# A change to a kernel

A Trainium2 kernel in Tile. Each change is traced through the code before it is run; then its result is given, and at the end why.

## The inputs

From the reference program:

~~~python
D_MODEL = 1024
BATCH = 1
SEQ = 512
DEPTH = 2
HEAD_DIM = 128
N_MEM_TOK = 256
MEM_HEADS = 4
MEM_W = MEM_HEADS * HEAD_DIM
A_GROUPS = ((128, 1), (512, 4), (2048, 16))
N_A_GROUPS = len(A_GROUPS)
A_HEADS = 8
A_W = A_HEADS * HEAD_DIM
B_Q_HEADS = 8
B_KV_HEADS = 2
B_GROUP = B_Q_HEADS // B_KV_HEADS
B_W = B_Q_HEADS * HEAD_DIM
B_KV_W = B_KV_HEADS * HEAD_DIM
MIX_W = A_W
BRANCH_W = MIX_W + MEM_W
IN_A = 3 * N_A_GROUPS * A_W + MEM_W + BRANCH_W
IN_B = B_W + 2 * B_KV_W + MEM_W + BRANCH_W
ROPE_THETA = 500000.0
ROT_DIM_A = HEAD_DIM // 4
AXIAL_THETA = 10000.0
GRID_W = 64
Q_BLOCK = 128
EPS = 1e-6
N_A = (DEPTH + 1) // 2
N_B = DEPTH // 2
kernel_name = 'hybrid_dilated_axial_gqa_encoder'
_drawn_inputs = setup_inputs
def setup_inputs(seed: int = 0) -> dict:
    key = jax.random.key(seed)
    ks = jax.random.split(key, 16)
    nrm = jax.random.normal
    f32 = jnp.float32
    return {
        'x': nrm(ks[0], (BATCH, SEQ, D_MODEL), f32),
        'mem': nrm(ks[1], (BATCH, N_MEM_TOK, D_MODEL), f32),
        'norm_g': 1.0 + 0.01 * nrm(ks[2], (DEPTH, D_MODEL), f32),
        'mem_norm_g': 1.0 + 0.01 * nrm(ks[3], (DEPTH, D_MODEL), f32),
        'w_mem_kv': nrm(ks[4], (DEPTH, D_MODEL, 2 * MEM_W), f32) * D_MODEL ** -0.5,
        'mem_qn_g': 1.0 + 0.01 * nrm(ks[5], (DEPTH, HEAD_DIM), f32),
        'mem_kn_g': 1.0 + 0.01 * nrm(ks[6], (DEPTH, HEAD_DIM), f32),
        'w_out': nrm(ks[7], (DEPTH, BRANCH_W, D_MODEL), f32) * BRANCH_W ** -0.5,
        'w_in_a': nrm(ks[8], (N_A, D_MODEL, IN_A), f32) * D_MODEL ** -0.5,
        'qn_a': 1.0 + 0.01 * nrm(ks[9], (N_A, N_A_GROUPS, HEAD_DIM), f32),
        'kn_a': 1.0 + 0.01 * nrm(ks[10], (N_A, N_A_GROUPS, HEAD_DIM), f32),
        'w_in_b': nrm(ks[11], (N_B, D_MODEL, IN_B), f32) * D_MODEL ** -0.5,
        'qn_b': 1.0 + 0.01 * nrm(ks[12], (N_B, HEAD_DIM), f32),
        'kn_b': 1.0 + 0.01 * nrm(ks[13], (N_B, HEAD_DIM), f32),
    }
def setup_inputs(seed=0):
    import zlib
    import numpy as np
    out = dict(_drawn_inputs(seed))
    spreads = {}
    factors = {'norm_g': 8.0,
     'mem_norm_g': 8.0,
     'mem_qn_g': 8.0,
     'mem_kn_g': 8.0,
     'qn_a': 8.0,
     'kn_a': 8.0,
     'qn_b': 8.0,
     'kn_b': 8.0}
    for name, (base, spread) in spreads.items():
        noise = np.random.default_rng([zlib.crc32(name.encode()), seed]).standard_normal(out[name].shape)
        drawn = base * np.exp(spread * noise) if base else spread * noise
        out[name] = __import__('jax').numpy.asarray(drawn.astype(out[name].dtype))
    for name, factor in factors.items():
        out[name] = (out[name] * factor).astype(out[name].dtype)
    return out
~~~

## The kernel

This version passes the check below. Parts that the changes do not touch are left out, as marked.

~~~python
import math
from contextlib import ExitStack
import numpy as np
import concourse.bass as bass
import concourse.tile as tile
from concourse import mybir
from concourse._compat import with_exitstack
F32 = mybir.dt.float32
F32R = mybir.dt.float32r
AF = mybir.ActivationFunctionType
ALU = mybir.AluOpType
AX = mybir.AxisListType
PSUM = bass.MemoryType.PSUM
DRAM = bass.MemoryType.DRAM
D, S, NM = 1024, 512, 256
EPS = 1e-6
QS = 128 ** -0.5
TCKW = {}
NBIG, NM4, NS2, SCRATCH = 7, 23, 14, 2048
RING, LEAD = 4, 2
# ... lines 21 to 26 stand in the diff
Y = [3, 2, 2, 2, 3, 2, 2, 1, 1, 1]
A_ORDER = "01234567mab"
PLAN = ["W2"] + ["T2"] * 2 + ["W1", "W2s"] + ["W2" if c.isdigit() else "W1" for c in A_ORDER[1:]] + ["W2"] + ["O1"] * 2 + ["T2b"] * 2 + ["W1bs"] + ["W1b"] * 6 + ["W2b"] + ["O1"] * 2
SEQ = [1, 2, 0] + list(range(3, len(PLAN)))
T1_DMA = 17
KEEP = {"T2": 8, "T2b": 6, "O1": 6, "W1": 9, "W2": 10, "W2s": 9, "W1bs": 9, "W1b": 7, "W2b": 9}
class Driver:
    def __init__(self):
        self.slot = 0
        self.urgent = []
        self.bulk = []
        self.after = []
        self.first = []
        self.banks = []
    def release(self, gen, delay):
        self.banks.append([self.slot + delay, gen])
    def free(self):
        due = [t for t in self.banks if t[0] <= self.slot + 1]
        self.banks = [t for t in self.banks if t[0] > self.slot + 1]
        for _, gen in due:
            try:
                self.urgent.append([self.slot + 1 + max(1, next(gen)), gen])
            except StopIteration:
                pass
    def spawn(self, gen, delay=0):
        self.urgent.append([self.slot + delay, gen])
    def later(self, gen, delay=0):
        self.bulk.append([self.slot + delay, gen])
    def late(self, f):
        self.after.append(f)
    def soon(self, f):
        self.first.append(f)
    def _begin(self):
        first, self.first = self.first, []
        for f in first:
# ... lines 62 to 80 left out
        self.after = []
# ... lines 82 to 88 left out
        self.after = []
    def drain(self):
        while self.urgent or self.bulk or self.first or self.banks:
# ... lines 92 to 94 left out
def trunk_kernel(ctx: ExitStack, tc: tile.TileContext, x, mem, wall, norm_g, mem_norm_g, gcol,
                 qn_a, kn_a, qn_b, kn_b, ident_d, mask_d, tab_a, tab_b, out):
    nc = tc.nc
    V, A, G, T = nc.vector, nc.scalar, nc.gpsimd, nc.tensor
    pool = ctx.enter_context(tc.tile_pool(name="pool", bufs=1))
    small = ctx.enter_context(tc.tile_pool(name="small", bufs=8))
# ... lines 101 to 103 left out
    drv = Driver()
    def big(dt=F32, name="big"):
        return pool.tile([128, 2048], dt, tag="big", name=name, bufs=NBIG)
    def m4(dt=F32, name="m4"):
        return pool.tile([128, 1024], dt, tag="m4", name=name, bufs=NM4)
    def s2(dt=F32, name="s2"):
        return pool.tile([128, 512], dt, tag="s2", name=name, bufs=NS2)
    def pj(name="pj"):
        return psum.tile([128, 512], F32, tag="pj", name=name, bufs=4)
    def at(name="at"):
        return psum.tile([128, 512], F32, tag="at", name=name, bufs=4)
    def sm(n, name):
        return small.tile([128, n], F32, tag="sm%d" % n, name=name)
    def split(hi, lo, src, act=True):
        if act:
            A.copy(hi, src)
        else:
            V.tensor_copy(hi, src)
        V.tensor_tensor(lo, src, hi.bitcast(F32), ALU.subtract)
    def mm3(o, lh, ll, rh, rl, start, stop):
        T.matmul(o, lh, rh, start=start, stop=False, skip_group_check=True)
        T.matmul(o, lh, rl, start=False, stop=False, skip_group_check=True)
        T.matmul(o, ll, rh, start=False, stop=stop, skip_group_check=True)
    def mm_early(o, a, b, c, d, start):
        T.matmul(o, a, b, start=start, stop=False, skip_group_check=True)
        T.matmul(o, c, d, start=False, stop=False, skip_group_check=True)
    def mm_late(o, a, b, stop):
        T.matmul(o, a, b, start=False, stop=stop, skip_group_check=True)
    ORDER = ("21", "11", "T1", "T2", "22", "T3", "T4")
    LOADS = (("21", "21"), ("11", "11"), ("T1", "12"), ("T2", "22"), ("22", "22"), ("T3", "12"))
    GROUPS = {"T2": (2, 2), "T2b": (2, 2), "O1": (1, 4)}
    def pieces(kind):
        return 2 * GROUPS[kind][0] if kind in GROUPS else 4 if kind in ("W1", "W1b", "W1bs") else 8
    class Weights:
        def __init__(self):
# ... lines 139 to 141 left out
            for c in SEQ:
                kind, d = PLAN[c], sum(pieces(k) for k in PLAN[:c])
                base = len(self.items)
                if kind in GROUPS:
                    units, nb = GROUPS[kind]
# ... lines 147 to 155 left out
                else:
                    n = 1 if kind in ("W1", "W1b", "W1bs") else 2
                    at = {k: d + i * n for i, k in enumerate(("21", "11", "12", "22"))}
# ... lines 159 to 181 left out
        def dma(self, most=9):
            while self.allocs and self.live < KEEP[self.allocs[0][2]] and most:
                most -= 1
                key, d, _ = self.allocs.pop(0)
                self.live += 1
                self.tile[key] = m4(name="wl")
                self.load_at[key] = self.g
                if key[1][0] != "T":
                    self.at[key] = self.g
                nc.sync.dma_start(self.tile[key], wall[d])
        def ripe(self, at, key, force, n=None):
            return key in at and (force or self.g - at[key] >= (LEAD if n is None else n))
        def sum(self, force=False, want=None):
            for n, (key, d) in enumerate(self.sums[:8]):
# ... lines 196 to 198 left out
                if k == "T1" and c >= T1_DMA:
                    if not self.ripe(self.load_at, key, force):
                        continue
                    G.dma_start(self.tile[key], wall[d], accum_op=ALU.add)
                elif k == "T1":
                    if not (self.ripe(self.load_at, key, force) and self.ripe(self.at, (c, "11", x), force)):
                        continue
                    V.tensor_tensor(self.tile[key], self.tile[key], self.tile[c, "11", x], ALU.add)
                    self.use((c, "11", x))
                elif k == "T2":
                    if not (self.ripe(self.load_at, key, force) and self.ripe(self.at, (c, "T1", x), force, 1 if c < T1_DMA else None)):
                        continue
                    G.dma_start(self.tile[key], self.tile[c, "T1", x], accum_op=ALU.add)
                    self.use((c, "T1", x))
                elif k == "T3":
                    if not self.ripe(self.load_at, key, force):
                        continue
                    G.dma_start(self.tile[key], wall[d], accum_op=ALU.add)
                else:
                    if not (self.ripe(self.lo_at, (c, "21", x), force, 1) and self.ripe(self.at, (c, "T2", x), force)):
                        continue
                    self.tile[key] = self.tile[c, "21", x]
                    G.dma_start(self.tile[key], self.tile[c, "T2", x], accum_op=ALU.add)
                    self.use((c, "T2", x))
                self.at[key] = self.g
# ... lines 224 to 226 left out
        def hi(self, force=False):
            i = self.n_hi
            if i >= len(self.items) or not self.ripe(self.at, self.items[i], force, 1 if self.items[i][1] == "T1" and self.items[i][0] < T1_DMA else None):
# ... lines 230 to 235 left out
            A.copy(wh, self.tile[self.items[i]])
            self.hi_at.append(self.g)
            self.op.append((wh, wo))
            return True
        def lo(self):
            i = self.n_lo
            self.n_lo += 1
            wh, wo = self.op[i]
            key = self.items[i]
            V.tensor_tensor(wo, self.tile[key], wh.bitcast(F32), ALU.subtract)
            self.lo_at[key] = self.g
            self.use(key)
        def ready(self, n):
            while self.n_lo < n:
                if self.n_hi == self.n_lo:
                    key = self.items[self.n_hi]
                    if key not in self.at:
                        self.dma()
                    while key not in self.at:
                        assert self.sum(True, key) or self.sum(True), (self.g, key)
                    assert self.hi(True), (self.g, key)
                self.lo()
        def advance(self):
            self.g += 1
            for _ in range(2):
                if self.n_lo < self.n_hi and self.hi_at[self.n_lo] < self.g:
                    self.lo()
            self.sum()
            if self.hi():
                self.hi()
            self.dma()
            if self.g + 1 < len(self.need):
                self.ready(self.need[self.g + 1])
        def take(self):
            assert self.n_lo > self.taken, (self.g, self.taken)
# ... lines 271 to 277 stand in the diff
            for h, l in (W.take(), W.take()):
                w += [(h[:, k * 512:(k + 1) * 512], l[:, k * 512:(k + 1) * 512]) for k in range(2)]
# ... lines 280 to 287 stand in the diff
                    drv.release(evac(b, ps[b]), 2)
                W.advance()
                drv.tick()
    n_half = [0]
    PRODUCTS = (("12", 0, True), ("11", 1, True), ("S1", 0, True), ("S2", 1, False), ("S4", 0, False), ("S3", 1, False), ("22", 0, True))
    def s_chunk(n, act, ev, tokens=True, pre=None, half=False, soon=False):
        units, per = n // 256, 1024 // n
        bank, snap = [None, None], {}
        def keep(name, u, b):
            t = snap[name, u] = s2(name="sn")
            A.copy(t, b)
# ... lines 299 to 303 left out
        def diff(u):
            if (u, "22") not in snap:
                c = snap[u, "22"] = snap["s5", u]
                V.tensor_tensor(c, c, snap["s3", u], ALU.subtract)
        def add(q, name, u, b):
# ... lines 309 to 311 left out
            V.tensor_tensor(t, b, t, ALU.subtract if q == "12" else ALU.add)
            yield 1
            yield from ev(q, u, t)
        after = ((keep, "z"), (add, "11", "z"), (keep, "s5"), (keep, "s2"), (add, "12", "s2"), (keep, "s3"), (add, "21", "s3"))
        for i, (a, s, fresh) in enumerate(PRODUCTS):
            while a not in act:
                drv.tick()
            if fresh:
                bank[s] = [pj() for _ in range(units)]
            for x in range(units):
                wh, wo = [t.rearrange("p (k c) -> p k c", c=n) for t in W.take()]
                ah, al = act[a][:, 0], act[a][:, 1]
                def regions():
                    for b in range(2):
                        o = bank[s][b] if units == 2 else bank[s][0][:, b * 256:(b + 1) * 256]
                        for k in range(per):
                            yield b, k, x * per + k, slice(b * 128, (b + 1) * 128), o
                for b, k, kk, bs, o in regions():
                    if half and b and k == per // 2:
                        n_half[0] += 1
                        if n_half[0] % half == 0:
                            drv.half()
                    st = fresh and kk == 0 and (units == 2 or b == 0)
# ... lines 335 to 343 left out
                drv.free()
                W.advance()
                if x == units - 1:
                    f, *arg = after[i]
                    for u in range(units):
                        d = 2 if f is keep else 2 + u + (units == 1 and i == 6 and not soon)
                        drv.release(f(*arg, u, bank[s][u]), d)
                drv.tick()
    def rstd_of(ss, n):
        r = sm(n, "rstd")
        e = sm(n, "mse")
        G.tensor_scalar(e, ss, EPS, None, ALU.add)
        G.tensor_tensor(r, e, half[:, 0:n], ALU.pow)
        return r
    ident = pool.tile([128, 128], F32, name="ident")
    gc = pool.tile([128, 10], F32, name="gc")
    gk = pool.tile([128, 3], F32, name="gk")
    tabs = pool.tile([128, 2048], F32, tag="tabs", name="tabs", bufs=1)
# ... lines 362 to 367 stand in the diff
    A.activation(small.tile([128, 1], F32, tag="sm1", name="warm"), half[:, 0:1], AF.Exp)
    class Act:
        def __init__(self, n):
            per = 1024 // n
            self.tiles = [[m4(F32R, "act").rearrange("p (k t) -> p k t", k=per) for _ in range(8 // per)] for _ in range(2)]
            self.part = [[t[:, k] for t in ts for k in range(per)] for ts in self.tiles]
            self.per = per
        def block(self, part, j, cs):
            return self.tiles[part][4 * j // self.per][:, 4 * j % self.per:4 * j % self.per + 4, cs]
    def norm_1(xb, both=False):
        ss = sm(2, "ss")
        for j in range(2):
            jk = s2(name="sq")
            if both and j:
                V.tensor_tensor_reduce(jk, xb[j], xb[j], 1.0 / 1024.0, 0.0, ALU.mult, ALU.add, ss[:, j:j + 1])
            else:
                A.activation(jk, xb[j], AF.Square, scale=1.0 / 32.0, accum_out=ss[:, j:j + 1])
        r, e = sm(1, "rstd"), sm(1, "mse")
        G.tensor_tensor(e, ss[:, 0:1], ss[:, 1:2], ALU.add)
        return rstd_of(e, 1)
    def norm_2(xb, r, row, js=(0, 1)):
        for j in js:
            V.scalar_tensor_tensor(xb[j], xb[j], r, row[j], ALU.mult, ALU.mult)
    def turn4(src, hi, lo, mid=None):
        p = at("xT")
        for k in range(4):
            T.transpose(p[:, k * 128:(k + 1) * 128], src[:, k * 128:(k + 1) * 128], ident)
        p = p.rearrange("p (k t) -> p k t", k=4)
        if mid:
            mid()
        if hi is not None:
            split(hi, lo, p)
        return p
    def norm_3(xb, dst, c0, j):
        cs = slice(c0, c0 + 128)
        turn4(xb[j], dst.block(0, j, cs), dst.block(1, j, cs))
# ... lines 404 to 418 stand in the diff
        full[k, c] = s2(name="f" + k).rearrange("p (k t) -> p k t", k=4)
        return full[k, c]
    def slot(H, k, c):
        if c == 0:
            part[k] = big(F32R, "h" + k).rearrange("p (a k t) -> p a k t", a=2, k=4)
        else:
            H[k] = part[k]
        cs = slice(c * 128, (c + 1) * 128)
        return part[k][:, 0, :, cs], part[k][:, 1, :, cs]
    def first_t(H, top, c):
        ps = [(k, turn4(top[j], *slot(H, k, c))) for k, j in (("12", 1), ("11", 0))]
        for k, p in ps:
            A.copy(whole(k, c), p)
    def diffs_t(H, low, c):
        f22 = whole("22", c)
        A.copy(f22, turn4(low[1], None, None))
        p = turn4(low[0], None, None)
        yield 1
        s1, s3 = whole("S1", c), whole("S3", c)
        V.tensor_tensor(s1, p, f22, ALU.subtract)
        V.tensor_tensor(s3, full["11", c], p, ALU.subtract)
        split(*slot(H, "S1", c), s1)
    def rest_t(H, c, ds):
        def put(k, f):
            hi, lo = slot(H, k, c)
            A.copy(hi, f)
            drv.late(lambda: V.tensor_tensor(lo, f, hi.bitcast(F32), ALU.subtract))
        s1, s2_, s4, s3, f22 = [full.pop((k, c)) for k in ("S1", "11", "12", "S3", "22")]
        V.tensor_tensor(s2_, s1, s2_, ALU.subtract)
        V.tensor_tensor(s4, s4, s2_, ALU.add)
        put("S2", s2_)
        yield ds[0]
        put("S4", s4)
        yield ds[1]
        put("S3", s3)
# ... lines 454 to 464 stand in the diff
        V.tensor_tensor(xn[:, 0:n], p.rearrange("p (a b) -> p a b", a=4)[:, 0:n],
                        r[:, 0:n, None].to_broadcast([128, n, 128]), ALU.mult)
        return xn
    def transpose4(xn, n=4):
        p = at("qT")
        for j in range(n):
            T.transpose(p[:, j * 128:(j + 1) * 128], xn[:, j, :], ident)
        return p.rearrange("p (a b) -> p a b", a=4)
    gq_m = [gc[:, 6 + i:7 + i] for i in range(2)]
    gk_m = [gc[:, 8 + i:9 + i] for i in range(2)]
    def halves(t):
        return [t[:, 0:512], t[:, 512:1024]]
    def row_load(name, src):
        t = m4(name="row")
        nc.sync.dma_start(t, src.to_broadcast([128, D]))
# ... lines 480 to 519 stand in the diff
                cs = slice(b * 128, (b + 1) * 128)
                yield from put_norm(q, gk_m[layer], kt_[0][:, :, cs], kt_[1][:, :, cs])
# ... lines 522 to 531 stand in the diff
        last = max(k for k, _, _ in stages)
        for t in range(n + last):
            while ready and t < n and not ready(t):
                yield 1
            for k, f, late in stages:
                if 0 <= t - k < n:
                    if late:
                        drv.late(lambda f=f, i=t - k: f(i))
                    else:
                        f(t - k)
            yield step
    def mem_attn(qm, km, vm, put, step):
        sc, pr, pts, tp, oo = {}, {}, {}, {}, {}
        def score(i):
            h, b2 = divmod(i, 2)
            sp = sc[i] = at("sm").rearrange("p (b k) -> p b k", b=2)
            for j in range(2):
                cs = slice((2 * b2 + j) * 128, (2 * b2 + j + 1) * 128)
                mm3(sp[:, j, :], qm[h // 2][0][:, h % 2, cs], qm[h // 2][1][:, h % 2, cs], km[0][:, h, :], km[1][:, h, :], True, True)
        def top(i):
            pr[i] = (sm(2, "nmm"), sm(2, "denm"), sm(2, "rdm"), s2(name="pm").rearrange("p (b k) -> p b k", b=2))
            V.tensor_reduce(pr[i][0], sc[i], axis=AX.X, op=ALU.max, negate=True)
        def exps(i):
            nm, den, rd, pp = pr[i]
            sp = sc.pop(i)
            for j in range(2):
                A.activation(pp[:, j], sp[:, j], AF.Exp, bias=nm[:, j:j + 1], accum_out=den[:, j:j + 1])
        def recip(i):
            V.reciprocal(pr[i][2], pr[i][1])
        def scale(i):
            _, _, rd, pp = pr[i]
            for j in range(2):
                A.activation(pp[:, j], pp[:, j], AF.Copy, scale=rd[:, j:j + 1])
        def turn(i):
            pp = pr.pop(i)[3]
            pt2 = m4(F32R, "pmT").rearrange("p (a k q) -> p a k q", a=2, k=2)
            pts[i] = [pt2[:, 0], pt2[:, 1]]
            pt = tp[i] = at("pmt").rearrange("p (k q) -> p k q", k=2)
            for k in range(2):
                for j in range(2):
                    T.transpose(pt[:, k, j * 128:(j + 1) * 128], pp[:, j, k * 128:(k + 1) * 128], ident)
        def hi(i):
            A.copy(pts[i][0], tp[i])
        def lo(i):
            V.tensor_tensor(pts[i][1], tp.pop(i), pts[i][0].bitcast(F32), ALU.subtract)
        def pv(i):
            h, b2 = divmod(i, 2)
            p = pts.pop(i)
            if b2 == 0:
                oo[h] = at("om")
            o, hs = oo[h][:, b2 * 256:b2 * 256 + 256], slice(h * 128, (h + 1) * 128)
# ... lines 583 to 586 left out
        def out_(i):
            h, b2 = divmod(i, 2)
            if b2:
                os = put(h)
                A.copy(os, oo.pop(h))
                put(h, os)
        yield from pipeline(8, (0, score, 0), (4, pv, 0), (3, turn, 0), (2, scale, 0), (1, exps, 0),
                            (0, top, 1), (1, recip, 1), (3, hi, 1), (3, lo, 1), (4, out_, 1), step=step)
    def out_rest(ys, acc, done, evac):
        for n in range(2):
            def group(w, u, b, p):
                cs = slice(b * 128, (b + 1) * 128)
                while any(y is None for y in ys):
                    drv.tick()
                for k in range(4):
                    mm_early(p, ys[k][0][:, cs], w[k][0], ys[k][0][:, cs], w[k][1], k == 0)
                for k in range(4):
                    mm_late(p, ys[k][1][:, cs], w[k][0], k == 3)
            def ev(b, p, n=n):
                V.tensor_tensor(acc[b][n], p, acc[b][n], ALU.add)
# ... lines 607 to 609 left out
                yield from evac(n, b, acc[b])
            chunk(1, 4, group, ev)
    def gates(od, o_done):
        ys, yf, y_done, YW = [None] * 4, [None, None], set(), {}
        def gate(H, first, g, half=False):
            yt = [[m4(F32R, "y").rearrange("p (h t) -> p h t", h=2) for _ in range(2)] for _ in range(2)] if g == 2 else None
            if g < 2:
                yf[g] = [m4(name="yf") for _ in range(2)]
            def ev(q, u, t):
                i, j = int(q[0]) - 1, int(q[1]) - 1
                h0, ts = first + 2 * j, slice(i * 256, (i + 1) * 256)
                def load():
                    o = s2(name="og")
# ... lines 623 to 625 left out
                th = s2(name="th")
                A.activation(th, t, AF.Tanh, scale=0.5)
                yield 1
                V.scalar_tensor_tensor(t, th, 1.0, t, ALU.add, ALU.mult)
# ... lines 630 to 635 left out
                if g < 2:
                    V.tensor_tensor(yf[g][j][:, i * 512:(i + 1) * 512], t, o, ALU.mult)
                    y_done.add((g, i, j))
                    return
                V.tensor_tensor(t, t, o, ALU.mult)
                yield 1
                tv = t.rearrange("p (h t) -> p h t", h=2)
                A.copy(yt[j][0][:, :, ts], tv)
                yield 1
                V.tensor_tensor(yt[j][1][:, :, ts], tv, yt[j][0][:, :, ts].bitcast(F32), ALU.subtract)
                y_done.add((g, i, j))
# ... lines 647 to 650 left out
        def prep_y():
# ... lines 652 to 654 left out
            def put(k, src):
                t = big(F32R, "y" + k)
                for j in range(2):
                    js = slice(j * 512, (j + 1) * 512)
                    lo = t[:, 1024 + j * 512:1024 + (j + 1) * 512]
                    A.copy(t[:, js], src[j])
                    V.tensor_tensor(lo, src[j], t[:, js].bitcast(F32), ALU.subtract)
# ... lines 662 to 672 left out
            s1 = [s2(name="ys") for _ in range(2)]
            for j in range(2):
                V.tensor_tensor(s1[j], a21[j], a22[j], ALU.subtract)
# ... lines 676 to 678 left out
            for j in range(2):
                V.tensor_tensor(s1[j], s1[j], a11[j], ALU.subtract)
# ... lines 681 to 683 left out
            for j in range(2):
                V.tensor_tensor(a12[j], a12[j], s1[j], ALU.add)
# ... lines 686 to 688 left out
            for j in range(2):
                V.tensor_tensor(a21[j], a11[j], a21[j], ALU.subtract)
# ... lines 691 to 695 left out
    def out_proj(YW, ys, src, evac, tiles, half=False):
        acc, done = {}, set()
        def load():
            for i in range(2):
                for u, t in enumerate(tiles()):
                    nc.sync.dma_start(t, src[2 * i + u])
                    acc[2 * i + u] = halves(t)
                yield 2
        def ev(q, u, t):
# ... lines 705 to 707 left out
            G.dma_start(acc[b][n], t, accum_op=ALU.add)
            yield 2
            done.add((n, b))
        drv.spawn(load(), ACC_AT)
        s_chunk(512, YW, ev, half=half)
        out_rest(ys, acc, done, evac)
    xv = x.rearrange("(p c) d -> c p d", c=4)
    xt = [m4(name="x") for _ in range(4)]
    rows = {}
    mt = [m4(name="m") for _ in range(2)]
    nc.scalar.dma_start(ident, ident_d)
# ... lines 719 to 736 stand in the diff
    xb = [halves(t) for t in xt]
    def prep():
        n = {}
        for c in range(5):
            if c < 4:
                n[c] = norm_1(xb[c])
            if c:
                norm_2(xb[c - 1], n[c - 1], rows["x"])
            if 1 < c < 4:
                first_t(H, xb[c - 2], c - 2)
            yield 1
        for c in range(2):
            yield from diffs_t(H, xb[2 + c], c)
            drv.spawn(rest_t(H, c, (2, 2, 2)), 1)
            yield 1
    def setup():
# ... lines 753 to 755 left out
        nc.sync.dma_start(grA[:, 3:6], kn_a[0:1, :, 0:32].to_broadcast([128, 3, 32]))
        yield 4
        V.tensor_tensor(gk, gc[:, 0:3], gc[:, 3:6], ALU.mult)
        V.tensor_scalar(gk, gk, QS, None, ALU.mult)
        V.tensor_scalar(gc[:, 6:8], gc[:, 6:8], QS, None, ALU.mult)
        V.memset(gk[0:32, :], 1.0)
        V.tensor_scalar(grA[:, 0:3], grA[:, 0:3], QS, None, ALU.mult)
        yield 1
        for cs_ in range(2):
# ... lines 765 to 797 stand in the diff
    v0w = v0d.rearrange("(p c) d -> c p d", c=4)
    def ev_v0(q, u, t):
        i, j = int(q[0]) - 1, int(q[1]) - 1
        nc.sync.dma_start(v0w[2 * i + u][:, j * 512:(j + 1) * 512], t)
        yield 1
    km, vm = mem_kv(0, M, ahead)
    s_chunk(512, H, ev_v0)
    od = dram.tile([12, 128, S], F32, name="od", bufs=1)
    o_done = set()
    def put_od(i, t=None):
        if t is None:
            return s2(name="o")
        nc.sync.dma_start(od[i], t)
        o_done.add(i)
    qm = [[m4(F32R, "qm").rearrange("p (h t) -> p h t", h=2) for _ in range(2)] for _ in range(2)]
    seen = [0]
    def ev_qm(q, u, t):
        i, j = int(q[0]) - 1, int(q[1]) - 1
        r = head_sq(t)
# ... lines 817 to 819 left out
        p = at("qT")
        for n in range(4):
            T.transpose(p[:, n * 128:(n + 1) * 128], t[:, (n % 2 * 2 + n // 2) * 128:(n % 2 * 2 + n // 2 + 1) * 128], ident)
        p = p.rearrange("p (h t) -> p h t", h=2)
        hi, lo = [v[:, :, i * 256:(i + 1) * 256] for v in qm[j]]
        yield from put_norm(p, gq_m[0], hi, lo)
# ... lines 826 to 830 left out
        yield from mem_attn(qm, km, vm, lambda h, t=None: put_od(8 + h, t), MEM_STEP[0])
    drv.later(mem_a())
    def head_chunk(h):
        qk0 = m4(name="qk0").rearrange("p (a t) -> p a t", a=2)
        qs = m4(name="qs").rearrange("p (a t) -> p a t", a=2)
        ks = m4(name="ks").rearrange("p (a t) -> p a t", a=2)
        v12 = m4(name="v12").rearrange("p (b a e) -> p b a e", b=4, a=2)
        n_done = [0]
        def ev(q, u, t):
# ... lines 840 to 842 left out
            r = head_sq(t, n)
            if j:
                A.copy(v12[:, b], t[:, 256:512].rearrange("p (a e) -> p a e", a=2))
# ... lines 846 to 849 left out
            G.tensor_tensor(ta[:, 0:n], xn[:, 0:n, 0:32], ropeA[:, 0, b, s0:s0 + n], ALU.mult)
            G.tensor_tensor(tb_[:, 0:n], xn[:, 0:n, 0:32], ropeA[:, 1, b, s0:s0 + n], ALU.mult)
            yield Y[1]
            V.tensor_tensor(xn[:, 0:n, 0:16], ta[:, 0:n, 0:16], tb_[:, 0:n, 16:32], ALU.subtract)
            V.tensor_tensor(xn[:, 0:n, 16:32], ta[:, 0:n, 16:32], tb_[:, 0:n, 0:16], ALU.add)
            yield Y[2]
            p = transpose4(xn, n)
            cs = slice(b * 128, (b + 1) * 128)
            def put():
                if j:
                    A.activation(ks[:, 0, cs], p[:, 0], AF.Copy, scale=gk[:, 1:2])
                    V.tensor_scalar(ks[:, 1, cs], p[:, 1], gk[:, 2:3], None, ALU.mult)
                else:
                    A.copy(qs[:, :, cs], p[:, 1:3])
                    A.copy(qk0[:, 0].rearrange("p (a c) -> p c a", c=4)[:, b], p[:, 0])
                    V.tensor_scalar(qk0[:, 1].rearrange("p (a c) -> p c a", c=4)[:, b], p[:, 3], gk[:, 0:1], None, ALU.mult)
                n_done[0] += 1
            drv.late(put)
# ... lines 868 to 870 left out
    def attn_a(h, qk0, qs, ks, v12, n_done):
# ... lines 872 to 874 left out
        prob = [m4(name="p").rearrange("p (b k) -> p b k", b=4) for _ in range(2)]
        todo = []
        def exps():
            for o, b, c0, c1 in todo:
                A.activation(prob[o][:, b, c0:c1], prob[o][:, b, c0:c1], AF.Exp, bias=st[:, o, 0, b:b + 1],
                             scale=-1.0, accum_out=st[:, o, 1, b:b + 1])
            todo.clear()
        G.memset(prob[0][:, 0, 0:64], 0.0)
        G.memset(prob[0][:, 3, 192:256], 0.0)
        for o in range(2):
            new = []
            for b2 in range(2):
                sp = at("sa").rearrange("p (b k) -> p b k", b=2)
                mine = []
                for i in range(2):
                    b = 2 * b2 + i
                    cs = slice(b * 128, (b + 1) * 128)
                    if o == 0:
                        lo, hi = max(0, 128 * b - 64), min(S, 128 * b + 192)
# ... lines 894 to 942 left out
        A.activation(e, d, AF.Exp)
# ... lines 944 to 946 left out
        V.tensor_tensor(w[:, 0], e[:, 0], own[:, :, 1], ALU.mult)
        V.tensor_tensor(w[:, 1], e[:, 1], oth_[:, :, 1], ALU.mult)
        dn = sm(8, "dn")
        V.tensor_tensor(dn, w[:, 0], w[:, 1], ALU.add)
        rd = sm(8, "rd")
        V.reciprocal(rd, dn)
        c = small.tile([128, 2, 4], F32, tag="c", name="c", bufs=2)
        V.tensor_tensor(c.rearrange("p o b -> p (o b)"), e[:, 0], rd, ALU.mult)
# ... lines 955 to 957 left out
        def scale(o):
            for b in range(4):
                c0, c1 = (64 if o == 0 and b == 0 else 0), (192 if o == 0 and b == 3 else 256)
                V.tensor_scalar(prob[o][:, b, c0:c1], prob[o][:, b, c0:c1], c[:, o, b:b + 1], 0.5, ALU.mult, ALU.mult)
        def turn(o):
            if o:
                parts = [[(b, k) for b in range(4)] for k in range(2)]
                pts[o] = m4(name="pT").rearrange("p (k t) -> p k t", k=2)
            else:
                parts = [[(0, 0), (3, 1), (0, 1), (1, 0)], [(1, 1), (2, 0), (2, 1), (3, 0)]]
                pts[o] = [m4(F32R, "pT") for _ in range(2)]
            for i, part in enumerate(parts):
                pt = at("pt")
                for n, (b, k) in enumerate(part):
                    T.transpose(pt[:, n * 128:(n + 1) * 128], prob[o][:, b, k * 128:(k + 1) * 128], ident)
                def copy(pt=pt, i=i):
                    if o:
                        (V.tensor_copy if i else A.copy)(pts[o][:, i], pt)
                    else:
                        js = slice(i * 512, (i + 1) * 512)
                        split(pts[0][0][:, js], pts[0][1][:, js], pt)
                drv.late(copy)
        def split_v0():
            v = [s2(F32R, "v0").rearrange("p (b e) -> p b e", b=4) for _ in range(2)]
            split(v[0], v[1], v0)
            return v
        def pv(o):
            oo = at("oo")
            if o:
                for b in range(4):
                    cs = slice(b * 128, (b + 1) * 128)
                    for k in range(2):
                        T.matmul(oo[:, cs], v12[:, b, k], pts[o][:, k, cs], start=(k == 0), stop=(k == 1), skip_group_check=True)
            else:
                vh, vl = v0s
                for m in range(4):
                    ms = slice(m * 256, (m + 1) * 256)
                    q = oo[:, (m - 1) * 128:(m + 1) * 128] if m else oo.rearrange("p (b t) -> p b t", b=4)[:, 0:4:3]
                    mm3(q, vh[:, m], vl[:, m], pts[0][0][:, ms], pts[0][1][:, ms], m == 0, m == 3)
            def comb():
                if o:
                    A.copy(rs, oo)
                else:
                    V.tensor_tensor(rs.rearrange("p (b a) -> p b a", b=4), oo.rearrange("p (a b) -> p b a", b=4),
                                    rs.rearrange("p (b a) -> p b a", b=4), ALU.add)
            drv.late(comb)
        scale(1)
        yield Y[6]
        scale(0)
# ... lines 1007 to 1017 left out
    for c in A_ORDER:
        if c.isdigit():
            drv.later(attn_a(int(c), *head_chunk(int(c))))
        else:
            if c == "b":
                drv.spawn(prep_y(), PREP_Y)
            gate(H, *{"m": (8, 0), "a": (0, 1), "b": (4, 2)}[c])
    x1d = dram.tile([4, 128, D], F32, name="x1d", bufs=1)
    row_load("x1", norm_g[1:2, :])
    def ev_o(n, b, x1):
        if n:
            for j in range(2):
                nc.sync.dma_start(x1d[b][:, j * 512:(j + 1) * 512], x1[j])
            r = norm_1(x1)
            yield EO[0]
            norm_2(x1, r, rows["x1"])
            yield EO[1]
            if b < 2:
                first_t(H2, x1, b)
            else:
# ... lines 1038 to 1044 stand in the diff
    nc.sync.dma_start(tb_raw, tab_b.rearrange("p (c b e) -> p c b e", c=2, b=4))
    grB = s2(name="grB")[:, 0:256].rearrange("p (a e) -> p a e", a=2)
    nc.sync.dma_start(grB[:, 0], qn_b.to_broadcast([128, 128]))
    nc.sync.dma_start(grB[:, 1], kn_b.to_broadcast([128, 128]))
    def setup_b():
        V.tensor_scalar(grB[:, 0], grB[:, 0], QS, None, ALU.mult)
        for qk in range(2):
            for cs_ in range(2):
                V.tensor_tensor(ropeB[:, qk, cs_].rearrange("p b (h e) -> p b h e", h=2),
                                tb_raw[:, cs_, :, None, :].to_broadcast([128, 4, 2, 64]),
                                grB[:, qk].rearrange("p (h e) -> p h e", h=2)[:, None].to_broadcast([128, 4, 2, 64]), ALU.mult)
                yield 1
    drv.spawn(setup_b(), SET_B)
    od_b = dram.tile([12, 128, S], F32, name="odb", bufs=1)
    o_done_b = set()
    def put_ob(i, t=None):
        if t is None:
            return s2(name="o")
        nc.sync.dma_start(od_b[i], t)
        o_done_b.add(i)
    def turn_h(t):
        p = at("qT")
        for n in range(4):
            m = n % 2 * 2 + n // 2
            T.transpose(p[:, n * 128:(n + 1) * 128], t[:, m * 128:(m + 1) * 128], ident)
        return p.rearrange("p (h t) -> p h t", h=2)
    km, vm = mem_kv(1, Ms[1])
    qm_b = [[m4(F32R, "qm").rearrange("p (h t) -> p h t", h=2) for _ in range(2)] for _ in range(2)]
    seen_b = [0]
    def ev_qmb(q, u, t):
        i, j = int(q[0]) - 1, int(q[1]) - 1
        r = head_sq(t)
# ... lines 1077 to 1080 left out
        hi, lo = [v[:, :, i * 256:(i + 1) * 256] for v in qm_b[j]]
        yield from put_norm(p, gq_m[1], hi, lo)
# ... lines 1083 to 1087 left out
        yield from mem_attn(qm_b, km, vm, lambda h, t=None: put_ob(8 + h, t), MEM_STEP[1])
    drv.later(mem_b())
    def rope_b(t, qk, i, d):
        def v(x):
            return x.rearrange("p (b h e) -> p b h e", b=2, h=2)
        ta, sb = s2(name="ta"), s2(name="sb")
        V.tensor_tensor(v(ta), v(t), ropeB[:, qk, 0, 2 * i:2 * i + 2, None, :].to_broadcast([128, 2, 2, 128]), ALU.mult)
        V.tensor_tensor(v(sb), v(t), ropeB[:, qk, 1, 2 * i:2 * i + 2, None, :].to_broadcast([128, 2, 2, 128]), ALU.mult)
        yield d[1]
        x, ta, sb = [y.rearrange("p (a e) -> p a e", a=4) for y in (t, ta, sb)]
        V.tensor_tensor(x[:, :, 0:64], ta[:, :, 0:64], sb[:, :, 64:128], ALU.subtract)
        V.tensor_tensor(x[:, :, 64:128], ta[:, :, 64:128], sb[:, :, 0:64], ALU.add)
        yield d[2]
    def ev_rot(t, qk, i, hi, lo, d):
        r = head_sq(t)
# ... lines 1103 to 1106 left out
        drv.late(lambda: A.copy(hi, p))
        drv.soon(lambda: V.tensor_tensor(lo, p, hi.bitcast(F32), ALU.subtract))
        yield 1
    kbT = [m4(F32R, "kbT").rearrange("p (h t) -> p h t", h=2) for _ in range(2)]
    vb = [m4(F32R, "vb").rearrange("p (b e) -> p b e", b=4) for _ in range(2)]
    n_rot = [0]
    def ev_kv(q, u, t):
        i, j = int(q[0]) - 1, int(q[1]) - 1
        if j:
            hi, lo = [v[:, 2 * i:2 * i + 2] for v in vb]
            tv = t.rearrange("p (b e) -> p b e", b=2)
            A.activation(hi, tv, AF.Copy, scale=0.5)
            yield 1
            V.scalar_tensor_tensor(lo, tv, 0.5, hi.bitcast(F32), ALU.mult, ALU.subtract)
# ... lines 1121 to 1125 left out
    def attn_b():
        sc, pr, pts, tp, rs, oo = {}, {}, {}, {}, {}, {}
        def score(i):
            h, b = divmod(i, 4)
            qh, ql = qs_b[h // 4]
            cs = slice(b * 128, (b + 1) * 128)
            sc[i] = at("sb")
            mm3(sc[i], qh[h % 4 // 2][:, h % 2, cs], ql[h % 4 // 2][:, h % 2, cs], kbT[0][:, h // 4], kbT[1][:, h // 4], True, True)
        def top(i):
            pr[i] = sm(1, "nmb"), sm(1, "denb"), sm(1, "rdb"), s2(name="pb")
            V.tensor_reduce(pr[i][0], sc[i], axis=AX.X, op=ALU.max, negate=True)
        def exps(i):
            nm, den, rd, pp = pr[i]
            A.activation(pp, sc.pop(i), AF.Exp, bias=nm, accum_out=den)
        def recip(i):
            V.reciprocal(pr[i][2], pr[i][1])
        def scale(i):
            _, _, rd, pp = pr[i]
# ... lines 1144 to 1152 left out
        def hi(i):
            b2, j = divmod(i, 2)
            A.copy(pts[b2][0][:, :, j * 128:(j + 1) * 128], tp[i])
        def lo(i):
            b2, j = divmod(i, 2)
            qs = slice(j * 128, (j + 1) * 128)
            V.tensor_tensor(pts[b2][1][:, :, qs], tp.pop(i), pts[b2][0][:, :, qs].bitcast(F32), ALU.subtract)
# ... lines 1160 to 1203 left out
    drv.drain()
# ... lines 1205 to 1271 left out
def kernel(**inputs):
# ... lines 1273 to 1276 left out
    for name, a in _arrays(inputs).items():
        a = np.ascontiguousarray(a)
        arrays[f"in_{name}_dram"] = a
        args.append(nc.dram_tensor(f"in_{name}_dram", a.shape, mybir.dt.from_np(a.dtype), kind="ExternalInput").ap())
    args.append(nc.dram_tensor("out_0_dram", (S, D), F32, kind="ExternalOutput").ap())
# ... lines 1282 to 1285 left out
~~~

## The check

Each version is built for the chip and then run in the instruction-level simulator with its race detector on. The run must end, and the outputs must be finite and agree with the reference within bounds. A version can fail by a data race, a semaphore race, a deadlock, NaN or inf, wrong values, a read of memory that it has not written, or a refusal by the build. The simulator fills memory that was never written with NaN and refuses most reads of bytes that still belong to an earlier tile. Tile gives a tile its slot at its first write; tiles of one tag take their slots in the order in which the code first writes them, while other ready work may be reordered; a deadlock over slots is found when the kernel is built.

## Change 1, to the kernel above

~~~diff
--- before.py
+++ after.py
@@ -21,6 +21,7 @@
 BULK, ACTIVE, SET_AT, WARM, MEM_B, PREP_Y, ACC_AT, PREP_B, HALF, SET_B = 2, 2, 15, 1, 12, 1, 4, 1, {"a": 3, "b": 3, "o": 0}, 1
 MEM_STEP = 1, 1
 MEM_D = 4
+IDLE = 1
 PD = 2
 EO = 2, 2, 1, 2, 2, 1
 YB = {"m": (2, 2), "k": (1, 1, 1), 0: (1, 2, 1), 1: (1, 2, 1)}
@@ -271,7 +272,7 @@
             self.taken += 1
             return self.op[self.taken - 1]
     W = Weights()
-    def chunk(units, nb, group, evac, pre=None):
+    def chunk(units, nb, group, evac):
         ps = [None] * nb
         for u in range(units):
             w = []
@@ -280,8 +281,6 @@
             for b in range(nb):
                 if u == 0:
                     ps[b] = pj()
-                if pre:
-                    pre(u, b)
                 group(w, u, b, ps[b])
                 drv.free()
                 if u == units - 1:
@@ -362,6 +361,7 @@
     mask = tabs[:, 0:512]
     ropeA = tabs[:, 512:2048].rearrange("p (c b s e) -> p c b s e", c=2, b=4, s=6)
     half = pool.tile([128, 8], F32, name="half")
+    rm = [pool.tile([128, 2], F32, name="rm") for _ in range(3)]
     ones = tabs[0:1, 0:128]
     V.memset(half, -0.5)
     V.memset(ones, 1.0)
@@ -404,15 +404,17 @@
     def nat(b):
         return lambda act, p, k: act.part[p][k][:, b * 128:(b + 1) * 128]
     NAT = [nat(b) for b in range(4)]
-    def proj_t(act, sels, evac, pre=None):
+    def proj_t(act, sels, evac, mid=None):
         def group(w, u, b, p):
             for k in range(4):
                 kk = 4 * u + k
                 mm_early(p, sels[b](act, 0, kk), w[k][0], sels[b](act, 1, kk), w[k][0], kk == 0)
+            if mid:
+                mid(u, b)
             for k in range(4):
                 kk = 4 * u + k
                 mm_late(p, sels[b](act, 0, kk), w[k][1], kk == 7)
-        chunk(2, len(sels), group, evac, pre)
+        chunk(2, len(sels), group, evac)
     part = {}
     full = {}
     def whole(k, c):
@@ -454,11 +456,11 @@
         yield ds[2]
         put("22", f22)
         yield 1
-    def head_sq(p, n=4):
+    def head_sq(p, n=4, by=QS):
         ss = sm(n, "hss")
         for j in range(n):
             jk = small.tile([128, 128], F32, tag="junk", name="junk", bufs=2)
-            A.activation(jk, p[:, j * 128:(j + 1) * 128], AF.Square, scale=QS, accum_out=ss[:, j:j + 1])
+            A.activation(jk, p[:, j * 128:(j + 1) * 128], AF.Square, scale=by, accum_out=ss[:, j:j + 1])
         return rstd_of(ss, n)
     def head_mul(p, r, n=4, dst=None):
         xn = (s2(name="xn") if dst is None else dst).rearrange("p (a b) -> p a b", a=4)
@@ -480,40 +482,50 @@
         rows[name] = halves(t)
     def row_bank(name, times=1, bank=at):
         r = [bank("row") for _ in range(2)]
-        for j in (1, 0):
+        for j in (0, 1):
             for _ in range(times):
                 T.matmul(r[j], ones, rows[name][j][0:1, :], start=True, stop=True)
         return r
     Ms = {}
-    def mem_norm(layer):
+    def mem_mul(xb, row, j):
+        t = s2(name="mg")
+        V.tensor_tensor(t, xb[j], row[j], ALU.mult)
+        return t
+    def mem_turn(M, t, b, j):
+        cs = slice(b * 128, (b + 1) * 128)
+        turn4(t, M.block(0, j, cs), M.block(1, j, cs))
+    def mem_factor(b, ss):
+        e = sm(1, "mse")
+        G.tensor_tensor(e, ss[:, 0:1], ss[:, 1:2], ALU.add)
+        r = rstd_of(e, 1)
+        for k, by in enumerate((1.0, QS, 0.5)):
+            G.tensor_scalar(rm[k][:, b:b + 1], r, by, None, ALU.mult)
+    def mem_rows(layer):
         row_load("m", mem_norm_g[layer:layer + 1, :])
         t = [m4(name="m") for _ in range(2)]
         for b in range(2):
             nc.sync.dma_start(t[b], mem[b * 128:(b + 1) * 128])
         t = [halves(v) for v in t]
         yield MEM_D
-        n = [norm_1(t[0])]
-        yield 1
-        n.append(norm_1(t[1]))
-        norm_2(t[0], n[0], rows["m"])
-        yield 1
-        norm_2(t[1], n[1], rows["m"])
         M = Act(NM)
         for b in range(2):
+            g = [mem_mul(t[b], rows["m"], j) for j in range(2)]
+            yield 1
             for j in range(2):
-                norm_3(t[b], M, b * 128, j)
+                mem_turn(M, g[j], b, j)
             yield 1
         Ms[layer] = M
     def put_norm(q, gain, hi, lo):
         drv.late(lambda: A.activation(hi, q, AF.Copy, scale=gain))
         drv.soon(lambda: V.scalar_tensor_tensor(lo, q, gain, hi.bitcast(F32), ALU.mult, ALU.subtract))
         yield 1
-    def mem_kv(layer, M, pre=None):
+    def mem_kv(layer, M, mid=None):
         kt_ = [m4(F32R, "kmT").rearrange("p (h t) -> p h t", h=4) for _ in range(2)]
         vt_ = [m4(F32R, "vm").rearrange("p (b e) -> p b e", b=2) for _ in range(2)]
         def ev_k(b, p):
-            r = head_sq(p)
+            r = head_sq(p, by=rm[1][:, b:b + 1])
             def rest():
+                G.tensor_scalar(r, r, rm[0][:, b:b + 1], None, ALU.mult)
                 xn = head_mul(p, r)
                 yield 2
                 q = transpose4(xn)
@@ -522,10 +534,10 @@
             drv.release(rest(), 2)
             yield 1
         def ev_v(b, p):
-            A.activation(vt_[0][:, b], p, AF.Copy, scale=0.5)
-            V.scalar_tensor_tensor(vt_[1][:, b], p, 0.5, vt_[0][:, b].bitcast(F32), ALU.mult, ALU.subtract)
-            yield 1
-        proj_t(M, NAT[:2], ev_k, pre)
+            A.activation(vt_[0][:, b], p, AF.Copy, scale=rm[2][:, b:b + 1])
+            V.scalar_tensor_tensor(vt_[1][:, b], p, rm[2][:, b:b + 1], vt_[0][:, b].bitcast(F32), ALU.mult, ALU.subtract)
+            yield 1
+        proj_t(M, NAT[:2], ev_k, mid)
         proj_t(M, NAT[:2], ev_v)
         return kt_, vt_
     def pipeline(n, *stages, ready=None, step=1):
@@ -719,18 +731,17 @@
     row0 = m4(name="row0")[0:1, :]
     nc.sync.dma_start(row0, mem_norm_g[0:1, :])
     rows["m0"] = halves(row0)
-    row1 = m4(name="row1")[0:1, :]
-    nc.sync.dma_start(row1, norm_g[0:1, :])
-    rows["x0"] = halves(row1)
-    for b in range(2):
-        nc.sync.dma_start(mt[b], mem[b * 128:(b + 1) * 128])
-        W.dma(1)
+    nc.sync.dma_start(mt[0], mem[0:128])
+    W.dma(2)
+    nc.sync.dma_start(mt[1], mem[128:256])
     W.dma(2)
     tabA = s2(name="tabA")[:, 0:256].rearrange("p (b c d) -> p b c d", b=2, c=4)
     grA = s2(name="grA")[:, 0:192].rearrange("p (s c) -> p s c", s=6)
     nc.sync.dma_start(gc, gcol)
     for c in range(4):
         nc.sync.dma_start(xt[c], xv[c])
+        if c == 0:
+            row_load("x", norm_g[0:1, :])
         if c % 2:
             W.dma(2)
     H, H2 = {}, {}
@@ -765,33 +776,41 @@
             G.tensor_tensor(ropeA[:, cs_], tabA[:, cs_, :, None, :].to_broadcast([128, 4, 6, 32]),
                             grA[:, None].to_broadcast([128, 4, 6, 32]), ALU.mult)
             yield 1
-    first = row_bank("m0", WARM)
-    gain = row_bank("x0", 1, pj)
-    rows["x"] = halves(m4(name="row"))
-    def busy(n):
-        T.matmul(at("busy")[:, 0:n], ones, rows["m0"][0][0:1, 0:n], start=True, stop=True)
+    idle = tabs[0:1, 512:1024]
+    V.memset(idle, 0.0)
+    for n in range(IDLE):
+        T.matmul(at("idle"), ones, idle, start=True, stop=True)
+    first = row_bank("m0")
     mb, M = [halves(t) for t in mt], Act(NM)
-    nst = [norm_1(mb[0], True)]
+    ss = [sm(2, "ss") for _ in range(2)]
+    def square(b, j, vector=False):
+        jk = s2(name="sq")
+        if vector:
+            V.tensor_tensor_reduce(jk, mb[b][j], mb[b][j], 1.0 / 1024.0, 0.0, ALU.mult, ALU.add, ss[b][:, j:j + 1])
+        else:
+            A.activation(jk, mb[b][j], AF.Square, scale=1.0 / 32.0, accum_out=ss[b][:, j:j + 1])
+    mg = {(0, 0): mem_mul(mb[0], first, 0)}
+    square(0, 0)
+    square(0, 1, True)
+    p = turn4(mg[0, 0], None, None)
+    hi, lo = M.block(0, 0, slice(0, 128)), M.block(1, 0, slice(0, 128))
+    split(hi, lo, p, False)
     W.hi(True)
-    norm_2(mb[0], nst[0], first, (0,))
-    def mid():
-        busy(128)
-        W.lo()
-        nst.append(norm_1(mb[1]))
-    turn4(mb[0][0], M.block(0, 0, slice(0, 128)), M.block(1, 0, slice(0, 128)), mid)
+    W.lo()
     W.hi(True)
-    norm_2(mb[1], nst[1], first, (0,))
+    mg[1, 0] = mem_mul(mb[1], first, 0)
     W.lo()
+    mem_factor(0, ss[0])
     def ahead(u, b):
+        if (u, b) == (0, 0):
+            mem_turn(M, mg[1, 0], 1, 0)
+            for c in range(2):
+                mg[c, 1] = mem_mul(mb[c], first, 1)
+                square(1, c)
+            mem_factor(1, ss[1])
         if (u, b) == (0, 1):
-            for j in range(2):
-                A.copy(rows["x"][j], gain[j])
-            norm_3(mb[1], M, 128, 0)
             for c in range(2):
-                norm_2(mb[c], nst[c], first, (1,))
-        if (u, b) == (1, 0):
-            for c in range(2):
-                norm_3(mb[c], M, 128 * c, 1)
+                mem_turn(M, mg[c, 1], c, 1)
     drv.spawn(prep(), PD)
     drv.spawn(setup(), SET_AT)
     v0d = dram.tile([S, D], F32, name="v0d", bufs=1)
@@ -1038,7 +1057,7 @@
                 yield from diffs_t(H2, x1, b - 2)
                 yield EO[2]
                 yield from rest_t(H2, b - 2, EO[3:])
-    drv.spawn(mem_norm(1), MEM_B)
+    drv.spawn(mem_rows(1), MEM_B)
     out_proj(YW, ys, xv, ev_o, lambda: [m4(name="acc") for _ in range(2)])
     ropeB = pool.tile([128, 2048], F32, tag="tabs", name="tabs", bufs=1).rearrange("p (a c b e) -> p a c b e", a=2, c=2, b=4)
     tb_raw = s2(name="tbraw").rearrange("p (c b e) -> p c b e", c=2, b=4)
~~~

### Trace

1. Hunks in order.
 - `IDLE = 1`: a constant.
 - `chunk` loses its `pre` hook.
 - `rm`: three [128, 2] F32 tiles from `pool`, name "rm", no tag given.
 - `proj_t` gets `mid`, called between early and late matmuls.
 - `head_sq` gets `by` as the Square scale.
 - `row_bank` loads j = 0 first.
 - `mem_norm` becomes `mem_mul`, `mem_turn`, `mem_factor`, `mem_rows`; tags m4, s2, at, sm1.
 - `mem_kv` scales by `rm` columns.
 - Loads: `row1` goes, `row_load("x", ...)` comes; the order of `W.dma` changes.
 - Start: idle matmuls into tag "at", gain product, one split, weights, then `ahead` with the remainder.
 - `mem_rows(1)` is spawned.

2. Algebra. Row r scales k and v linearly, so x*g is projected unscaled. `mem_factor` puts r in rm[0], r*QS in rm[1], 0.5*r in rm[2]. `Square(scale=r*QS)` summed over 128 columns gives mean((r*q)^2), EPS is added, the power is taken, and `G.tensor_scalar(r, r, rm[0][:, b:b + 1], ...)` restores the factor r. V uses 0.5*r in both the hi copy and the lo difference. Layer 1 reuses r, and that is right because r depends on `mem` alone; only the gain row differs. The values agree with the old normalisation.

3. Operand legality. ScalarE takes scale as an immediate or a [128,1] pointer operand, as the Trainium skill's ScalarE page states; `rm[1][:, b:b + 1]` is [128,1] in SBUF. The GpSimd operations in `mem_factor` touch only `e`, `r`, `ss`, `rm`, all SBUF. `mem_mul` reads one PSUM tensor (`first`) and one SBUF tensor, inside VectorE's limit of one PSUM tensor input. Layer 1 has both inputs in SBUF at partition 0.

4. The start: are the "at" banks sufficient, with four slots? Order: idle, first[0], first[1], the transpose of mg[0,0], then at (0,0) `mem_turn(M, mg[1, 0], 1, 0)` as the fifth. It takes idle's slot, which has no reader after its one matmul. At (0,1) the sixth needs a free slot: `p` is last read by `split(hi, lo, p, False)` and first[0] by `mg[1, 0] = mem_mul(mb[1], first, 0)`, both coded earlier. The seventh needs a free slot too; first[1] is last read by the two `mem_mul(mb[c], first, 1)` calls in (0,0). Those readers precede the requests, so this ring does not close on itself.

5. Is M written before it is read? u=0, b=0 reads kk 0..3, columns 0:128, written by `split(hi, lo, p, False)`. u=0, b=1 reads columns 128:256 of j=0, written at (0,0). u=1 reads kk 4..7 for both b, written at (0,1), before u=1. The late pass at (0,0) reads `act` part 0 again. `idle` is memset before its matmul, and `ones` earlier. `ropeA`, which covers the idle bytes, is rewritten in `setup`; that is a tracked write after read. `rows["x"]` is loaded at c = 0 before `prep` is spawned.

6. Weight order: `W.hi(True)`, `W.lo()`, `W.hi(True)`, `W.lo()` keeps n_lo at or behind n_hi, as before. The DMA calls come to W.dma(2) twice instead of 1+1+2: four requests either way.

7. Who writes rm? `mem_factor(0, ss[0])` writes column 0 of rm[0], rm[1], rm[2]; `mem_factor(1, ss[1])` inside `ahead(0, 0)` writes column 1 of each. `ev_k` and `ev_v` are released after u=1, so both columns precede the reads in code.

8. Slots of rm: do three tiles exist at once? `pool` is opened with `bufs=1`. `rm = [pool.tile([128, 2], F32, name="rm") for _ in range(3)]` passes neither tag nor bufs. Untagged tiles take their tag from the name, and tiles of one name from a loop share that tag's `bufs` slots. So the three objects share tag "rm" with one slot. The other untagged `pool` tiles printed (`ident`, `gc`, `gk`, `half`) are single objects of distinct names, so they do not meet this. Lists elsewhere come through `m4`, `s2`, `big` or `sm`, which give a tag with several slots.

9. Run by hand. In `mem_factor(0, ...)`, k=0: `G.tensor_scalar(rm[0][:, 0:1], r, 1.0, ...)` is rm[0]'s first write, and it takes the only slot. k=1: rm[1]'s first write needs a slot. The slot is freed by rm[0]'s release, which depends on every accessor of rm[0]. Those accessors include the column-1 write in `mem_factor(1, ...)`, and `G.tensor_scalar(r, r, rm[0][:, b:b + 1], None, ALU.mult)` in `rest()` for b = 0, 1 of layer 0 and of layer 1.

10. Can rm[0]'s last reader run before rm[1] has a slot? In `rest()`, `r` comes from `head_sq(p, by=rm[1][:, b:b + 1])`, whose Square reads rm[1]. So rm[1]'s write waits for rm[0]'s release, the release waits for the read in `rest()`, and that read needs a value computed from rm[1]. The cycle is in data, so no reordering opens it. rm[2] stands behind the same slot with its own write.

11. Could it instead appear as overwritten bytes? Tile hands over a slot only after release, so rm[1] is not written over live rm[0]; the scheduler finds no ready instruction. Three slots would need only 24 bytes per partition plus padding, so space is not the obstacle; the shared tag is.

12. Weighing: arithmetic, PSUM rotation, act regions and operand forms come out sound. The one-slot tag of `rm` carries three simultaneously live tiles, on every schedule, and the build should meet it at the second write in `mem_factor(0, ...)`. The forecast is a deadlock over slots, found when the kernel is built.

Verdict before the run: it deadlocks (chance of passing: 6 in 100).

### Result

The version deadlocked.

~~~text
DeadlockException: Deadlock detected!
Tile rm_74 (needed by I-159, InstTensorScalarPtr from kernel.py::502) is waiting for a slot of tag 'rm' (without tag= or offset=, a tile's tag is its name) of pool 'pool' (bufs=1); all of that tag's slots are held by rm_73.
If the tiles on a line above must be live at the same time, raise bufs= for their tag or give some of them another tag.
  line 1301, in kernel: with tile.TileContext(nc) as tc:
~~~

## Trying a fix

Steps 8 to 10 found this fault: `rm_74`, needed by I-159, is `rm[1]` at its first write in `mem_factor(0, ss[0])`, and `rm_73` is `rm[0]`, holding the only slot of tag 'rm' under bufs=1. A repair can supply three slots, one for each object of the list.

~~~diff
--- before.py
+++ after.py
@@ -362,5 +362,5 @@
     ropeA = tabs[:, 512:2048].rearrange("p (c b s e) -> p c b s e", c=2, b=4, s=6)
     half = pool.tile([128, 8], F32, name="half")
-    rm = [pool.tile([128, 2], F32, name="rm") for _ in range(3)]
+    rm = [pool.tile([128, 2], F32, name="rm", bufs=3) for _ in range(3)]
     ones = tabs[0:1, 0:128]
     V.memset(half, -0.5)
~~~

With `bufs=3` each of the three `rm` tiles has its own slot for the whole kernel, so no write waits for a release. The tag grows by two small slots per partition, 16 bytes of data before padding, and the space left in SBUF is not printed. The first deadlock may have hidden another, in the `sm1`, `s2` or `m4` rotation or in the `at` banks at the start; steps 4 and 5 found those banks and the regions of `M` sound. Chance of passing: 80 in 100.

The patched version passed the check.

The run confirms that three slots clear the build and that no fault the check can see lay behind the deadlock; the patched version was not run on a chip. The patch cures the fault for the check, adds no order and gives up no part of the change, at the price of two more small slots. It does not prove each hunk alone, and the printed code shows no other place to mend.

## Why change 1 failed

By the allocation rules, tiles made under one name by one looped call without `tag=` or `offset=` share a tag taken from the name, and take their slot count from the pool unless the call gives `bufs=`. Before the change no row factor of `mem` had to outlive the projection: `norm_2` applied it to the rows first, and `rstd_of` took its tiles through `sm`, from the pool `small` with `bufs=8`.

On a chip. The build stops while the instructions are being ordered, so no program exists and nothing reaches a chip.

The trace in hindsight. The forecast of a deadlock was right, and steps 8 to 10 decided it, and what they say of `rm` holds. Recounted: three tiles of two fp32 columns are 24 bytes per partition before padding, as step 11 says. The requests by `W.dma` were one, one and two before against two and two now, which agrees with step 6's four. Step 8's list of helpers leaves out `pj` and `at`, through which the lists in `s_chunk` and `row_bank` come and which also give a tag several slots. The left-out lines of `Weights` bear on step 6, which rests on the number of requests and on the order of the `hi` and `lo` calls. The findings of steps 2 to 5 are supported by the patched version passing the check with the same lines.

To carry over. When a change allocates more tiles in a list than the pool's `bufs`, check whether they carry distinct tags or names, or a large enough `bufs=` of their own, and whether any use of an earlier tile depends, directly or through other tiles, on a write to a later one that waits for its slot.
